# A change to a kernel

A Trainium2 kernel in raw Bass. Each change is traced through the code before it is run; then its result is given, and at the end why.

## The inputs

From the reference program:

~~~python
D_MODEL = 1024
BATCH = 1
SEQ = 1024
DEPTH = 1
CHUNK = 64
D_MIX = D_MODEL
D_CONV = D_MIX // 2
CONV_GROUPS = 8
CONV_WIDTH = 31
HEAD_DIM = 64
N_HEADS = (D_MIX - D_CONV) // HEAD_DIM
N_KV = 2
GROUP = N_HEADS // N_KV
WINDOW = 128
WINDOW_CHUNKS = WINDOW // CHUNK
IN_COLS = 2 * D_CONV + N_HEADS * HEAD_DIM + 2 * N_KV * HEAD_DIM
N_EXPERTS = 32
TOP_K = 4
D_FF = D_MODEL
SWIGLU_LIMIT = 7.0
SWIGLU_ALPHA = 1.702
EXPERT_BLOCK = 128
EPS = 1e-5
kernel_name = "hybrid_conformer_swa_sink_moe_block"
_drawn_inputs = setup_inputs
def setup_inputs(seed: int = 0) -> dict:
    key = jax.random.key(seed)
    ks = jax.random.split(key, 20)
    f32 = jnp.float32
    nrm = lambda k, shape, s: jax.random.normal(k, shape, f32) * s
    return {
        "x": nrm(ks[0], (BATCH, SEQ, D_MODEL), 1.0),
        "norm1_g": 1.0 + nrm(ks[1], (D_MODEL,), 0.02),
        "w_in": nrm(ks[2], (D_MODEL, IN_COLS), D_MODEL ** -0.5),
        "conv_w": nrm(ks[3], (CONV_WIDTH, D_CONV), CONV_WIDTH ** -0.5),
        "conv_b": nrm(ks[4], (D_CONV,), 0.02),
        "conv_ln_g": 1.0 + nrm(ks[5], (D_CONV,), 0.02),
        "conv_ln_b": nrm(ks[6], (D_CONV,), 0.02),
        "q_norm_g": 1.0 + nrm(ks[7], (HEAD_DIM,), 0.02),
        "k_norm_g": 1.0 + nrm(ks[8], (HEAD_DIM,), 0.02),
        "sinks": nrm(ks[9], (N_HEADS,), 1.0),
        "w_out": nrm(ks[10], (D_MIX, D_MODEL), D_MIX ** -0.5),
        "norm2_g": 1.0 + nrm(ks[11], (D_MODEL,), 0.02),
        "router_w": nrm(ks[12], (D_MODEL, N_EXPERTS), D_MODEL ** -0.5),
        "router_b": nrm(ks[13], (N_EXPERTS,), 0.01),
        "w1": nrm(ks[14], (N_EXPERTS, D_MODEL, 2 * D_FF), D_MODEL ** -0.5),
        "b1": nrm(ks[15], (N_EXPERTS, 2 * D_FF), 0.02),
        "w2": nrm(ks[16], (N_EXPERTS, D_FF, D_MODEL), D_FF ** -0.5),
        "b2": nrm(ks[17], (N_EXPERTS, D_MODEL), 0.02),
    }
def setup_inputs(seed=0):
    import zlib
    import numpy as np
    out = dict(_drawn_inputs(seed))
    spreads = {}
    factors = {'q_norm_g': 6.055, 'k_norm_g': 3.577, 'sinks': 4.121, 'b1': 5.498, 'b2': 6.289}
    for name, (base, spread) in spreads.items():
        noise = np.random.default_rng([zlib.crc32(name.encode()), seed]).standard_normal(out[name].shape)
        drawn = base * np.exp(spread * noise) if base else spread * noise
        out[name] = __import__('jax').numpy.asarray(drawn.astype(out[name].dtype))
    for name, factor in factors.items():
        out[name] = (out[name] * factor).astype(out[name].dtype)
    return out
~~~

## The kernel

This version passes the check below. Parts that the changes do not touch are left out, as marked.

~~~python
from contextlib import ExitStack
import numpy as np
import concourse.bass as bass
from concourse import mybir
P = 128
SEQ, D = 1024, 1024
NT = SEQ // P
KD = D // P
D_CONV, WIDTH = 512, 31
CT = D_CONV // P
PAD = WIDTH - 1
HD, NH, NKV = 64, 8, 2
GROUP = NH // NKV
QKV = NH * HD + 2 * NKV * HD
CHUNK = 64
WIN = 3 * CHUNK
NE, TOPK, FF = 32, 4, 1024
MT = FF // P
SLOTS = 256
WIDTHS = [128, 136, 144, 152, 176, 192, 256]
TQ = 64
QMAX = NE + SEQ * TOPK // SLOTS
QROW = D // 4 + NE
# ... lines 24 to 26 left out
HALF = 512
BANK_PAIRS = ((0, 2), (1, 3))
def hybrid_block(nc, x, norm1_g, w_in, conv_w, conv_b, conv_ln_g, conv_ln_b, q_norm_g, k_norm_g, sinks,
                 w_out, norm2_g, router_w, router_b, w1, b1, w2, b2, out):
    f32, bf16, i32, u32 = mybir.dt.float32, mybir.dt.bfloat16, mybir.dt.int32, mybir.dt.uint32
    ALU, ACT, AX = mybir.AluOpType, mybir.ActivationFunctionType, mybir.AxisListType
    ds = bass.ds
    x2 = x.rearrange("b s d -> (b s) d")
# ... lines 35 to 40 stand in the diff
            return ctx.enter_context(nc.sbuf_tensor(name, shape, dt))
        def sem(name):
            return ctx.enter_context(nc.semaphore(name))
        KW = 256
        arena = sb("arena", [P, 184 * KW + 192])
        def part(kib, *shape):
            at = int(kib * KW)
            n = int(np.prod(shape))
            flat = arena[:, at:at + n]
            if len(shape) == 1:
                return flat
            if len(shape) == 2:
                return flat.rearrange("p (a b) -> p a b", a=shape[0])
            return flat.rearrange("p (a b c) -> p a b c", a=shape[0], b=shape[1])
        w1_sb = part(0, KD, 2 * FF)
        w2_sb = part(64, MT, D)
        xT = part(96, KD, SLOTS)
        act = part(104, MT, SLOTS)
        yT = part(112, KD, SLOTS)
        g1 = part(120, 2, SLOTS)
        sg = part(122, 2, SLOTS)
        l1 = part(124, 2, SLOTS)
        tt = part(126, 2, SLOTS)
        gath = part(128, 2, ROW)
# ... lines 65 to 71 stand in the diff
        sq = part(2.5, QKV - NKV * HD)
        qn = part(5, GROUP + 1, NKV, HD)
        qT = part(7.5, GROUP, P)
        S = part(9.5, NH, WIN)
        prob = part(15.5, NH, SLOTS)
        PTc = part(23.5, NH, P)
        PTp = part(27.5, NH, CHUNK)
        w_qkv = part(32, KD, QKV)
        sigb = part(56, 2, HALF)
        valb = part(60, 2, HALF)
        w_cv = part(64, KD, 2 * D_CONV)
        w_o = part(64, KD, D)
        uT = part(96, KD, SEQ)
        hb = part(96, 4, D)
        vrow = part(112, 2, ROW)
        zT = part(128, CT, PAD + SEQ)
        sqT = part(56, CT, HALF)
        xh = part(128, 2, D)
        vT = part(136, KD, P)
        sqx = part(24, D)
# ... lines 92 to 100 left out
        b2_rows = part(160, D)
        ident = sb("ident", [P, P])
# ... lines 103 to 151 left out
        tabI = sb("tabI", [P, 3 * TQ + 4], i32)
# ... lines 153 to 155 left out
        idx_next = sb("idx_next", [P, 2], i32)
        first_rows = sb("first_rows", [2, 2], i32)
        idx_pass = sb("idx_pass", [P, 2], i32)
        idx_cur = sb("idx_cur", [P, 2], i32)
        gate_cur = sb("gate_cur", [P, 2])
        gsel = sb("gsel", [P, 2, 4])
        gate_pass = sb("gate_pass", [P, 2])
# ... lines 163 to 168 stand in the diff
        lnv = sb("lnv", [P, 2, NT // 2])
        lnr = sb("lnr", [P, 2, NT // 2])
        b1c = sb("b1c", [P, 2 * MT])
        G1, G2, CB, LG, LB, QG, KG, CW = 0, 8, 16, 20, 24, 28, 29, 32
        def col(c):
            return cols[:, c:c + 1]
        bank = [ctx.enter_context(nc.psum_tensor(f"bank{b}", [P, HALF], f32)) for b in range(8)]
        x_in = [sem(f"x_in{t}") for t in range(NT)]
        wcv_in, wqkv_in, wo_in = [sem(f"wcv_in{i}") for i in range(2)], sem("wqkv_in"), sem("wo_in")
        first_tap, gate_mm, val_mm, rden_ready, s_clear = (
            sem(n) for n in ("first_tap", "gate_mm", "val_mm", "rden_ready", "s_clear"))
        rows_in, small_in = sem("rows_in"), sem("small_in")
        xh_in = [sem(f"xh_in{i}") for i in range(2)]
        b2_in, ident_ready, consts = sem("b2_in"), sem("ident_ready"), sem("consts")
        cols_mm, cols_done, b1_mm, b1_done = sem("cols_mm"), sem("cols_done"), sem("b1_mm"), sem("b1_done")
        xsq, xss, xrs, u_ready = sem("xsq"), sem("xss"), sem("xrs"), sem("u_ready")
        ut_mm, ut_act, ut_dve = sem("ut_mm"), sem("ut_act"), sem("ut_dve")
        glu_mm, glu_ev, z_ready = sem("glu_mm"), sem("glu_ev"), sem("z_ready")
        q_mm, kv_mm, q_ev, kv_ev = sem("q_mm"), sem("kv_mm"), sem("q_ev"), sem("kv_ev")
        hss, hrs, qn_ready = sem("hss"), sem("hrs"), sem("qn_ready")
        qt_mm, qt_ev, s_mm, s_ev = sem("qt_mm"), sem("qt_ev"), sem("s_mm"), sem("s_ev")
        m_ready, e_ready, p_ready = sem("m_ready"), sem("e_ready"), sem("p_ready")
        pt_mm, pt_ev, o_mm, o_ev = sem("pt_mm"), sem("pt_ev"), sem("o_mm"), sem("o_ev")
        conv_done, mean_mm, cen_done, csq_done, var_mm = (sem(n) for n in (
            "conv_done", "mean_mm", "cen_done", "csq_done", "var_mm"))
        lvar, lrs, ln_mm, cn_done, mix_ready = (sem(n) for n in ("lvar", "lrs", "ln_mm", "cn_done", "mix_ready"))
        wo_mm, h_half, h_ready, h_sq, h_rs, v_ready = (sem(n) for n in (
            "wo_mm", "h_half", "h_ready", "h_sq", "h_rs", "v_ready"))
        vt_mm, vt_ev, lg_mm, lg_neg, eg_ready, gate_ready, mask_ready, lt_mm, lt_ev, fold_ready = (
            sem(n) for n in ("vt_mm", "vt_ev", "lg_mm", "lg_neg", "eg_ready", "gate_ready", "mask_ready", "lt_mm", "lt_ev",
                             "fold_ready"))
        y_ready = sem("y_ready")
        row_out = [sem(f"row_out{i}") for i in range(2)]
        h_out = [sem(f"h_out{i}") for i in range(4)]
        rank_mm, diag_ready, tab_mm, tab_ready = (sem(n) for n in ("rank_mm", "diag_ready", "tab_mm", "tab_ready"))
        w1_in = [sem(f"w1_in{c}") for c in range(2)]
        w2_in = [sem(f"w2_in{c}") for c in range(2)]
        oh_ready, idx_mm, idx_ready = sem("oh_ready"), sem("idx_mm"), sem("idx_ready")
        gath_in = [sem(f"gath_in{h}") for h in range(2)]
        first_tok_ready = sem("first_tok_ready")
        quad_in, g2_in, spots_ready, spread_mm, idx_q_ready = (sem(n) for n in (
            "quad_in", "g2_in", "spots_ready", "spread_mm", "idx_q_ready"))
        xt_mm, xt_ev, cur_ready = sem("xt_mm"), sem("xt_ev"), sem("cur_ready")
# ... lines 212 to 218 stand in the diff
        ATTN = range(NT)
        EARLY, UNITS = 2, 2 * CT
        def unit_of(s):
            return EARLY + s if EARLY + s < UNITS else None
        block = ctx.enter_context(nc.Block())
        def store_rows(sp, t):
            sp.wait_ge(h_ready, t + 1)
            sp.dma_start(out2[t * P:(t + 1) * P, :], hb[:, t % 4, :]).then_inc(h_out[t % 4], 16)
            sp.wait_ge(gate_ready, t + 1)
            sp.dma_start(rows_d[t * P:(t + 1) * P, :], vrow[:, t % 2, :]).then_inc(row_out[t % 2], 16)
        def expert(w, e):
            return w[e] if isinstance(e, int) else w[ds(e, 1), :, :].rearrange("e a b -> (e a) b")
        def load_w1(sp, c, e):
            src = expert(w1, e)
            for side in range(2):
                lo = side * FF + c * HALF
                sp.dma_start(w1_sb[:, :, lo:lo + HALF],
                             src[:, lo:lo + HALF].rearrange("(k p) n -> p k n", p=P)).then_inc(w1_in[c], 16)
        def load_w2(sp, c, e):
            src = expert(w2, e)
            sp.dma_start(w2_sb[:, :, c * HALF:(c + 1) * HALF],
                         src[:, c * HALF:(c + 1) * HALF].rearrange("(k p) n -> p k n", p=P)).then_inc(w2_in[c], 16)
# ... lines 241 to 246 stand in the diff
                return v.rearrange("(r c) -> r c", r=n)
            as_rows = [(rows30[0:8, :], rows(norm1_g, 8)), (rows30[8:16, :], rows(norm2_g, 8)),
                       (rows30[16:20, :], rows(conv_b, 4)), (rows30[20:24, :], rows(conv_ln_g, 4)),
                       (rows30[24:28, :], rows(conv_ln_b, 4)),
                       (rows30[28:29, 0:HD], rows(q_norm_g, 1)), (rows30[28:29, HD:P], rows(q_norm_g, 1)),
                       (rows30[29:30, 0:HD], rows(k_norm_g, 1)), (rows30[29:30, HD:P], rows(k_norm_g, 1)),
                       (rows_cw[0:WIDTH, :], conv_w)]
            assert len(as_rows) == N_ROWS
            for dst, src in as_rows:
                sp.dma_start(dst, src).then_inc(rows_in, 16)
            for t in range(NT):
                sp.dma_start(xin[:, t, :], x2[t * P:(t + 1) * P, :]).then_inc(x_in[t], 16)
            for i, (lo, n) in enumerate(((0, P), (P, D_CONV - P))):
                for side in range(2):
                    at = side * D_CONV + lo
# ... lines 262 to 266 left out
            for g in range(NKV):
                lo = D_CONV + g * GROUP * HD
                sp.dma_start(w_o[g * HD:(g + 1) * HD, CT:KD, :],
                             w_out[lo:lo + GROUP * HD, :].rearrange("(j p) n -> p j n", p=HD)).then_inc(wo_in, 16)
            sp.wait_ge(conv_done, 2)
            sp.dma_start(g2_row, norm2_g.rearrange("(o n) -> o n", o=1).to_broadcast([P, D])).then_inc(g2_in, 16)
# ... lines 273 to 293 left out
            load_b2(sp, 0)
            sp.wait_ge(tab_ready, 1)
            n_pass = sp.value_load(tabI[0:1, 3 * TQ:3 * TQ + 1], min_val=NE, max_val=QMAX)
            with sp.Fori(1, n_pass) as q:
                e = sp.value_load(tabI[0:1, ds(q, 1)], min_val=0, max_val=NE - 1)
# ... lines 299 to 308 stand in the diff
        def older_bank(s):
            return 5 if s == NT - 1 else 2
        def o_bank(s):
            return 4 if s == NT - 1 else 3
        def gather_first(pool):
            pool.wait_ge(idx_ready, 1)
            pool.sem_inc(pool_past, 1)
            for h in range(2):
                pool.indirect_dma_start(out=gath[:, h, :], out_offset=None, in_=rows_d,
                                        in_offset=bass.IndirectOffsetOnAxis(ap=idx_next[:, h:h + 1], axis=0)
                                        ).then_inc(gath_in[h], 16)
        def gather_quads(pool, groups):
            pool.sem_inc(pool_past, 1)
            for g in groups:
# ... lines 323 to 332 stand in the diff
            def link(ins):
                own[0] += 1
                ins.then_inc(pool_own, 1)
                pool.wait_ge(pool_own, own[0])
            def rsqrt_mean(dst, src, n, done):
                w = src.shape[-1]
                link(pool.tensor_scalar(src, src, 1.0 / n, EPS, ALU.mult, ALU.add))
                pool.tensor_tensor(dst, src, mhalf[:, 0:w], ALU.pow).then_inc(done, 1)
            link(pool.memset(ident[:], 0.0))
            link(pool.affine_select(out=ident[:], in_=ident[:], compare_op=ALU.not_equal, fill=1.0, base=0,
                                    pattern=[[-1, P]], channel_multiplier=1))
            pool.sem_inc(ident_ready, 1)
            link(pool.memset(mhalf[:, 0:16], -0.5))
            link(pool.memset(zT[:, :, 0:PAD], 0.0))
            for t in range(NT):
                pool.wait_ge(xss, t + 1)
                rsqrt_mean(rs[:, 0, t:t + 1], ss[:, 0, t:t + 1], D, xrs)
# ... lines 350 to 365 left out
            pool.sem_inc(consts, 1)
            def glu(i):
                pool.wait_ge(glu_ev, 2 * (i + 1))
                c, h = divmod(i, 2)
                pool.tensor_tensor(zT[:, c, PAD + h * HALF:PAD + (h + 1) * HALF], sigb[:, i % 2, :],
                                   valb[:, i % 2, :], ALU.mult).then_inc(z_ready, 1)
# ... lines 372 to 389 left out
            for t in range(NT):
                pool.wait_ge(h_sq, t + 1)
                rsqrt_mean(rs[:, 2, t:t + 1], ss[:, 2, t:t + 1], D, h_rs)
            for i in range(2):
                pool.wait_ge(row_out[i], 16 * (NT // 2))
            gather_first(pool)
            for i in range(4):
                pool.wait_ge(h_out[i], 16 * (NT // 4))
# ... lines 398 to 423 stand in the diff
            def sigmoids():
                for m in range(MT):
                    a.wait_ge(g1_ready, q8 + m + 1)
# ... lines 427 to 466 stand in the diff
            def link(ins):
                own[0] += 1
                ins.then_inc(act_own, 1)
                a.wait_ge(act_own, own[0])
            def rows(v, n):
                return v.rearrange("(r c) -> r c", r=n)
            small = [(rows_b1, b1.rearrange("e (m c) -> (e m) c", c=P).rearrange("(g r) c -> r g c", r=P)),
                     (rw[:], router_w.rearrange("(k p) e -> p k e", p=P)),
                     (sink[:], rows(sinks, 1).to_broadcast([P, NH])),
                     (rb[:], rows(router_b, 1).to_broadcast([P, NE]))]
# ... lines 477 to 482 left out
            def take_uT(g):
                h, k = divmod(g, KD)
# ... lines 485 to 489 left out
            for dst, src in small:
                a.dma_start(dst, src).then_inc(small_in, 16)
# ... lines 492 to 498 left out
            def take_gate(i, src):
                if i >= 2:
                    a.wait_ge(z_ready, i - 1)
                a.activation(sigb[:, i % 2, :], src[:], ACT.Sigmoid).then_inc(glu_ev, 1)
            def take_val(i, src):
                a.activation(valb[:, i % 2, :], src[:], ACT.Copy).then_inc(glu_ev, 1)
            def tap_zero(i):
                c, h = divmod(i, 2)
                a.wait_ge(z_ready, i + 1)
                a.activation(cT[:, c, h * HALF:(h + 1) * HALF], zT[:, c, h * HALF:(h + 1) * HALF], ACT.Identity,
                             scale=col(CW + c * WIDTH), bias=col(CB + c)).then_inc(first_tap, 1)
# ... lines 510 to 514 left out
            def take_q(s):
                a.wait_ge(q_mm, s + 1)
                a.activation(qs[:, 0:HALF], bank[4][:], ACT.Copy)
                a.activation(sq[:, 0:HALF], bank[4][:], ACT.Square).then_inc(q_ev, 1)
            def take_kv(s):
# ... lines 520 to 524 left out
                a.activation(vv[:, s, :], bank[5][:, P:2 * P], ACT.Copy).then_inc(kv_ev, 1)
# ... lines 526 to 530 left out
            def take_scores(s):
# ... lines 532 to 535 left out
                lo = CHUNK if s == 0 else 0
                for n, b in enumerate(BANK_PAIRS[0] + BANK_PAIRS[1]):
                    a.wait_ge(s_mm, 4 * s + n + 1)
                    src = bank[b][:, 0:2 * WIN].rearrange("p (h w) -> p h w", h=2)
                    a.activation(S[0:CHUNK, 2 * b:2 * b + 2, lo:2 * CHUNK], src[0:CHUNK, :, lo:2 * CHUNK], ACT.Copy,
                                 scale=HD ** -0.5)
                    a.activation(S[CHUNK:P, 2 * b:2 * b + 2, CHUNK:], src[CHUNK:P, :, CHUNK:], ACT.Copy,
                                 scale=HD ** -0.5).then_inc(s_ev, 1)
# ... lines 544 to 558 left out
            def take_PT(s):
                for g in range(NKV):
                    a.wait_ge(pt_mm, 3 * s + g + 1)
                    a.activation(PTc[:, g * GROUP:(g + 1) * GROUP, :],
                                 bank[g][:].rearrange("p (j q) -> p j q", j=GROUP), ACT.Copy).then_inc(pt_ev, 1)
# ... lines 564 to 570 left out
            def squares(h):
                if h == 1:
                    a.wait_ge(var_mm, 1)
                for c in range(CT):
                    a.wait_ge(cen_done, CT * h + c + 1)
                    a.activation(sqT[:, c, :], cT[:, c, h * HALF:(h + 1) * HALF], ACT.Square).then_inc(csq_done, 1)
            def swish(h):
                for c in range(CT):
                    a.wait_ge(cn_done, CT * h + c + 1)
                    src = cT[:, c, h * HALF:(h + 1) * HALF]
                    a.activation(src, src, ACT.Silu, bias=col(LB + c), scale=col(LG + c)).then_inc(mix_ready, 1)
# ... lines 582 to 622 left out
            def take_vT(t, sides=(0, 1)):
                if t >= 1:
                    a.wait_ge(lt_mm, t)
                for b in sides:
                    a.wait_ge(vt_mm, 2 * t + b + 1)
                    a.activation(vT[:, 4 * b:4 * b + 4, :], bank[4 + b][:].rearrange("p (k q) -> p k q", k=4),
                                 ACT.Copy).then_inc(vt_ev, 1)
            def take_lT(t):
                a.wait_ge(lt_mm, t + 1)
                a.activation(lgT[:], bank[6][:, 0:P], ACT.Copy).then_inc(lt_ev, 1)
            def gate_exp(t):
                a.wait_ge(lg_neg, t + 1)
                a.activation(eg[:], lg[:], ACT.Exp, bias=gs[:, 0:1]).then_inc(eg_ready, 1)
# ... lines 636 to 655 left out
            for h in range(2):
                a.wait_ge(gath_in[h], 16)
                a.activation(first_tok[:, h, :].rearrange("p (k q r) -> p q k r", k=KD, q=4),
                             gath[:, h, :].rearrange("p (q c) -> p q c", q=4)[:, :, 0:D // 4]
                             .rearrange("p q (k r) -> p q k r", k=KD), ACT.Copy
                             ).then_inc(first_tok_ready, 1)
            for i in range(2):
                a.wait_ge(h_out[i], 16 * (NT // 4))
            for i in range(4):
                a.wait_ge(xt_mm, i + 1)
                for k in (2 * i, 2 * i + 1):
# ... lines 667 to 672 stand in the diff
                over = a.value_load(tabI[0:1, ds(q + 64, 1)])
                act_pass(a, q, over)
        OWN = 32
        def take_codes(v):
            return v.tensor_copy(idf[:], bank[6][:, 0:4])
        def take_idx(v, dst):
            codes = idf[:].rearrange("p (h c) -> p c h", c=2)
            return v.scalar_tensor_tensor(dst, codes[:, 0], float(P), codes[:, 1], ALU.mult, ALU.add)
        def dve_pass(v, q, e, e_next, prep, one_hots):
            q8 = v.snap(q * 8)
            q32 = v.snap(q * OWN)
            own = [0]
            def link(ins):
                own[0] += 1
                ins.then_inc(dve_loop, 1)
                v.wait_ge(dve_loop, q32 + own[0])
            link(v.tensor_copy(b1c[:], b1T[:, ds(e * (2 * MT), 2 * MT)]))
            def hidden_a(m):
                r = m % 2
                if m >= 2:
                    v.wait_ge(act_ready, q8 + (m - 1))
                v.wait_ge(hid_mm, q8 + m + 1)
                v.tensor_scalar(g1[:, r, :], bank[r][:, 0:SLOTS], b1c[:, m:m + 1], LIMIT, ALU.add, ALU.min
                                ).then_inc(g1_ready, 1)
                v.tensor_scalar(l1[:, r, :], bank[r][:, SLOTS:], b1c[:, MT + m:MT + m + 1], LIMIT + 1.0,
                                ALU.add, ALU.min).then_inc(hid_free, 1)
            def hidden_b(m):
                r = m % 2
                v.wait_ge(sg_ready, q8 + m + 1)
                own[0] += 1
                v.tensor_tensor(tt[:, r, :], g1[:, r, :], sg[:, r, :], ALU.mult).then_inc(dve_loop, 1)
                v.wait_ge(dve_loop, q32 + own[0])
                v.sem_inc(sg_free, 1)
                v.scalar_tensor_tensor(act[:, m, :], l1[:, r, :], 1.0 - LIMIT, tt[:, r, :], ALU.max, ALU.mult
                                       ).then_inc(act_ready, 1)
            link(prep(rank[:, :, ds(e_next, 1)].rearrange("p t o -> p (t o)"), baseB[:, ds(q + 1, 1)]))
            one_hots()
            hidden_a(0)
            for m in range(1, MT):
                hidden_a(m)
                if m < MT - 1:
                    hidden_b(m - 1)
                if m == MT - 2:
                    hidden_b(m)
                if m == 2:
                    v.wait_ge(idx_mm, q + 2)
                    link(take_codes(v))
                    link(take_idx(v, idxf[:]))
                    link(v.tensor_copy(idx_pass[:], idx_next[:]))
                    v.tensor_copy(idx_next[:], idxf[:]).then_inc(idx_ready, 1)
# ... lines 723 to 738 stand in the diff
                if g % 2 == 1:
# ... lines 740 to 754 stand in the diff
            own = [0]
            def link(ins):
                own[0] += 1
                ins.then_inc(dve_own, 1)
                v.wait_ge(dve_own, own[0])
# ... lines 760 to 762 left out
            def norm_x(t):
                v.wait_ge(xrs, t + 1)
                v.tensor_scalar(xin[:, t, :], xin[:, t, :], rs[:, 0, t:t + 1], None, ALU.mult).then_inc(u_ready, 1)
            def take_uT(g):
                h, k = divmod(g, KD)
                v.wait_ge(ut_mm, g + 1)
                v.tensor_scalar(uT[:, k, h * HALF:(h + 1) * HALF], bank[7][:], col(G1 + k), None, ALU.mult
# ... lines 770 to 796 left out
            v.tensor_scalar_add(b1v[:, :, MT:], b1v[:, :, MT:], 1.0).then_inc(b1_done, 1)
# ... lines 798 to 804 left out
            def tap(c, lo, hi, j):
                v.wait_ge(first_tap, 2 * c + hi)
                lo, n = lo * HALF, (hi - lo) * HALF
# ... lines 808 to 810 left out
                if c == CT - 1 and j == WIDTH - 1:
                    v.sem_inc(conv_done, 1)
# ... lines 813 to 817 left out
            def norm_qk(s, blocks):
# ... lines 819 to 829 left out
                v.tensor_tensor(qn[:, GROUP], qs[:, HALF:HALF + P].rearrange("p (g d) -> p g d", g=NKV),
                                r[:, NH:10].unsqueeze(2).to_broadcast([P, NKV, HD]), ALU.mult).then_inc(qn_ready, 1)
# ... lines 832 to 849 left out
            def rescale(h):
                v.wait_ge(ln_mm, h + 1)
                v.wait_ge(cen_done, CT * (h + 1))
                for c in range(CT):
                    t_ = cT[:, c, h * HALF:(h + 1) * HALF]
                    v.tensor_tensor(t_, t_, bank[4][:], ALU.mult).then_inc(cn_done, 1)
# ... lines 856 to 883 left out
            def residual(t, sides=(0, 1)):
# ... lines 885 to 887 left out
                for b in sides:
                    v.wait_ge(wo_mm, 2 * t + b + 1)
                    v.tensor_tensor(hb[:, t % 4, b * HALF:(b + 1) * HALF], bank[mixed_bank(t) + b][:],
                                    xh[:, t % 2, b * HALF:(b + 1) * HALF], ALU.add).then_inc(h_ready if b else h_half, 1)
            def norm_v(t):
# ... lines 893 to 897 left out
                src = hb[:, t % 4, :].rearrange("p (k q r) -> p q k r", k=KD, q=4)
# ... lines 899 to 903 left out
            def route(t):
# ... lines 905 to 921 left out
                v.tensor_scalar(vrow[:, t % 2, :].rearrange("p (q c) -> p q c", q=4)[:, :, D // 4:],
                                gg[:].unsqueeze(1).to_broadcast([P, 4, NE]), gs[:, 2:3], None, ALU.mult).then_inc(gate_ready, 1)
# ... lines 924 to 957 left out
            take_idx(v, idx_next[:]).then_inc(idx_ready, 1)
# ... lines 959 to 977 left out
            link(v.tensor_reduce(t1(OWN_KEY), hits, AX.X, ALU.add))
            v.tensor_scalar(t1(OWN_CIRC), t1(OWN_KEY), qcol[:], 1.0 / P, ALU.subtract, ALU.mult)
            link(v.tensor_scalar(hits, keys, t1(OWN_KEY), None, ALU.is_lt))
            link(v.tensor_reduce(t1(AT), hits, AX.X, ALU.add))
            link(v.tensor_scalar(hits, circ, t1(OWN_CIRC), None, ALU.is_equal))
            v.tensor_reduce(t1(RUN), hits, AX.X, ALU.add)
            link(v.tensor_tensor(t1(WRAP), t1(OWN_CIRC), tier[:, 0:1], ALU.add))
            link(v.scalar_tensor_tensor(t1(PACK), t1(WRAP), float(P), t1(RUN), ALU.mult, ALU.add))
            link(v.tensor_scalar(t1(TIER), t1(WRAP), float(len(WIDTHS)), -float(len(WIDTHS)), ALU.is_ge, ALU.mult))
            link(v.tensor_tensor(t1(TIER), t1(TIER), t1(WRAP), ALU.add))
            link(v.tensor_scalar(place[:], iota_c[:, 0:TQ], t1(AT), None, ALU.is_equal))
            for i, c in enumerate((EXPERT, TIER, PACK, BASE)):
                last = v.tensor_scalar(diag[:, i * TQ:(i + 1) * TQ], place[:], t1(c), None, ALU.mult)
            last.then_inc(diag_ready, 1)
            v.wait_ge(tab_mm, 1)
            v.tensor_copy(tabI[:, 0:3 * TQ], bank[1][:, 0:3 * TQ])
            v.tensor_copy(baseB[:], bank[1][:, 3 * TQ:4 * TQ])
            v.tensor_scalar(tabI[:, 3 * TQ + 1:3 * TQ + 2], wraps[:], 0.0, 1.0, ALU.is_gt, ALU.add)
            v.tensor_scalar(tabI[:, 3 * TQ:3 * TQ + 1], dead[:], -1.0, float(P), ALU.mult, ALU.add).then_inc(tab_ready, 1)
# ... lines 997 to 1002 stand in the diff
            link(v.tensor_tensor(rka[:], rka[:], nE[:].unsqueeze(1).to_broadcast([P, NT, NE]), ALU.add))
# ... lines 1004 to 1009 stand in the diff
            n_pass = v.value_load(tabI[0:1, 3 * TQ:3 * TQ + 1], min_val=NE, max_val=QMAX)
            with v.Fori(0, n_pass) as q:
                e = v.value_load(tabI[0:1, ds(q, 1)])
                e_next = v.value_load(tabI[0:1, ds(q + 1, 1)])
                dve_pass(v, q, e, e_next, prep, one_hots)
        def pe_pass(pe, q, n, slots_to_tokens):
            mm = pe.matmul
            q2, q4, q8 = pe.snap(q * 2), pe.snap(q * 4 + 4), pe.snap(q * 8)
            q16, q32 = pe.snap(q * 16 + 16), pe.snap(q * 32 + 32)
            for m in range(MT):
                if m % 4 == 0:
                    pe.wait_ge(w1_in[m // 4], q32)
                pe.wait_ge(hid_free, q8 + m + 1)
                for side in range(2):
                    lo = side * FF + m * P
                    for k in range(KD):
                        if m == 0 and side == 0 and k == 0:
                            pe.wait_ge(xt_ev, q4)
                        last = mm(bank[m % 2][:, side * SLOTS:side * SLOTS + n],
                                  w1_sb[:, k, lo:lo + P], xT[:, k, 0:n],
                                  start=k == 0, stop=k == KD - 1)
                last.then_inc(hid_mm, 1)
# ... lines 1032 to 1064 stand in the diff
                    pe.wait_ge(yt_ev, q2)
                for m in ms:
                    if b == 0:
                        pe.wait_ge(act_ready, q8 + m + 1)
                    last = mm(bank[4 + b][:], act[:, m, 0:P], w2_sb[:, m, b * HALF:(b + 1) * HALF],
                              start=m == 0, stop=m == MT - 1)
                if MT - 1 in ms:
                    last.then_inc(yt_mm, 1)
            if n == P:
                down_rows(0, range(MT))
                down_rows(1, range(MT))
                return
            down(0, range(MT - 1))
# ... lines 1078 to 1090 stand in the diff
            pe.wait_ge(ident_ready, 1)
            pe.wait_ge(rows_in, 16 * N_ROWS)
            pe.transpose(bank[4][:, 0:30], rows30[0:30, :], ident[0:30, 0:30])
            for c in range(CT):
                last = pe.transpose(bank[4][:, CW + c * WIDTH:CW + (c + 1) * WIDTH], rows_cw[0:WIDTH, c * P:(c + 1) * P],
                                    ident[0:WIDTH, 0:WIDTH])
            last.then_inc(cols_mm, 1)
            def trans_u(h):
                pe.wait_ge(u_ready, 4 * (h + 1))
                for g in range(h * KD, (h + 1) * KD):
                    if g >= 2:
                        pe.wait_ge(ut_act if g % 2 == 0 else ut_dve, g // 2)
                    for t in range(4):
                        last = pe.transpose(bank[6 + g % 2][:, t * P:(t + 1) * P],
                                            xin[:, 4 * h + t, (g % KD) * P:(g % KD + 1) * P], ident[:])
                    last.then_inc(ut_mm, 1)
            def gated(i, side, dst):
                c, h = divmod(i, 2)
                lo = side * D_CONV + c * P
# ... lines 1110 to 1113 left out
            for i in range(EARLY):
# ... lines 1115 to 1122 left out
                pe.wait_ge(ut_act, KD // 2 * (i + 1))
                pe.wait_ge(ut_dve, KD // 2 * (i + 1))
# ... lines 1125 to 1155 left out
            def trans_q(s):
# ... lines 1157 to 1164 left out
                pe.transpose(bank[7][:, 0:P], flat[:, GROUP, :], ident[:]).then_inc(qt_mm, 1)
# ... lines 1166 to 1207 left out
            def out_half(t, part_, sides=(0, 1), ins=range(CT)):
# ... lines 1209 to 1221 left out
                for b in sides:
                    for i in ins:
                        src = (aT if part_ == 0 else cT)[:, i, t * P:(t + 1) * P]
# ... lines 1225 to 1293 left out
            def fold_logits(u):
                pe.wait_ge(lt_ev, u + 1)
                mm(bank[6][:, P:P + NE], lgT[:], fold[:], start=True, stop=True).then_inc(lg_mm, 1)
# ... lines 1297 to 1378 left out
            def first_x(i, h):
                if i >= 2 and h == 0:
                    pe.wait_ge(xt_ev, i - 1)
                for k in (2 * i, 2 * i + 1):
                    at = (k % 2) * SLOTS + h * P
                    last = pe.transpose(bank[6 + i % 2][:, at:at + P], first_tok[:, h, k * P:(k + 1) * P], ident[:])
                if h == 1:
                    last.then_inc(xt_mm, 1)
            for h in range(2):
                pe.wait_ge(first_tok_ready, h + 1)
                for i in range(2):
                    first_x(i, h)
                if h == 0:
                    keep_busy(3)
                    pe.wait_ge(diag_ready, 1)
                    mm(bank[1][:, 0:4 * TQ], ones_f[:], diag[:], start=True, stop=True).then_inc(tab_mm, 1)
# ... lines 1395 to 1400 stand in the diff
            done = pe.alloc_register("passes_done")
            pe.reg_mov(done, 0)
            with pe.Fori(0, n_laps) as lap:
                lap_base = pe.snap(lap * (len(WIDTHS) * P))
                def passes(length, n):
                    with pe.Fori(0, length):
                        q = pe.snap(done, min_val=0, max_val=QMAX - 1)
                        pe_pass(pe, q, n, slots_to_tokens)
                        pe.reg_add(done, done, 1)
                for i, n in enumerate(WIDTHS):
                    first = pe.snap(done, min_val=0, max_val=QMAX)
                    entry = pe.value_load(tabI[0:1, ds(first + 2 * TQ, 1)])
                    entry = pe.snap(entry - lap_base)
# ... lines 1414 to 1419 stand in the diff
    import concourse.bacc as bacc
    from concourse.bass_utils import run_bass_kernel_spmd
    nc = bacc.Bacc("TRN2", target_bir_lowering=False, num_devices=1)
    arrays, args = {}, []
    for name in _INS:
        a = np.ascontiguousarray(inputs[name])
        arrays[f"in_{name}"] = a
        args.append(nc.dram_tensor(f"in_{name}", a.shape, mybir.dt.from_np(a.dtype), kind="ExternalInput").ap())
    out = nc.dram_tensor("out", (1, SEQ, D), mybir.dt.float32, kind="ExternalOutput").ap()
# ... lines 1429 to 1431 left out
~~~

## The check

Each version is built for the chip and then run in the instruction-level simulator with its race detector on. The run must end, and the outputs must be finite and agree with the reference within bounds. A version can fail by a data race, a semaphore race, a deadlock, NaN or inf, wrong values, a read of memory that it has not written, or a refusal by the build. The simulator fills memory that was never written with NaN and refuses most reads of bytes that still belong to an earlier tile. The race detector takes semaphore waits and drains, with what follows from them, as order. Queue order serves between TensorE's matmuls and transposes, except in the row-tile case below; on another engine it does not order a compute instruction's write after an earlier compute instruction's read, whatever the distance. It also counts as data races, when nothing orders them, two engines on one PSUM bank and 32-partition quadrant, reads included; two matmuls from different row tiles of one tiling mode into one bank and quadrant; and two Pool instructions in which different Q7 cores both read or both write the same 16 partitions, the cores being counted from each operand's start partition. A wait on an engine's compute instruction covers its earlier compute instructions. Most reads of SBUF or PSUM bytes last written under another tensor's name are refused, padding included.

## Change 1, to the kernel above

~~~diff
--- before.py
+++ after.py
@@ -35,6 +35,7 @@
     out2 = out.rearrange("b s d -> (b s) d")
     rows_d = nc.dram_tensor("token_rows", [SEQ, ROW], f32, kind="Internal").ap()
     quads_d = rows_d.rearrange("s (q c) -> (s q) c", q=4)
+    out_quads = out2.rearrange("s (q c) -> (s q) c", q=4)
     with ExitStack() as ctx:
         ctx.enter_context(nc.allow_non_contiguous_dma(reason="small constants"))
         def sb(name, shape, dt=f32):
@@ -65,7 +66,9 @@
         gath_q = part(128, 8, QROW)
         first_tok = part(120, 2, D)
         g2_row = part(140, D)
-        ytok = part(144.5, 2, D)
+        y_quads = part(144.5, 8, D // 4)
+        y_turned = part(164.5, 8, D // 4)
+        ytok = part(172.5, D)
         zeros = part(140, D)[0:2, :]
         onehot = part(152.5, 1024).bitcast(bf16).rearrange("p (t s) -> p t s", t=NT)
         qs = part(0, QKV - NKV * HD)
@@ -163,6 +166,11 @@
         idxf = sb("idxf", [P, 2])
         spots = sb("spots", [P, 2, 4])
         idx_q = sb("idx_q", [P, 8], i32)
+        idx_q_pass = sb("idx_q_pass", [P, 8], i32)
+        idx_q_cur = sb("idx_q_cur", [P, 8], i32)
+        gate_q_pass = sb("gate_q_pass", [P, 8])
+        gate_q_cur = sb("gate_q_cur", [P, 8])
+        b2c = sb("b2c", [P, KD])
         copies = sb("copies", [P, P])
         quad = sb("quad", [P, 4])
         quad_id = sb("quad_id", [P, 1])
@@ -212,7 +220,8 @@
         hid_mm, hid_free, g1_ready, sg_ready, sg_free, act_ready = (sem(n) for n in (
             "hid_mm", "hid_free", "g1_ready", "sg_ready", "sg_free", "act_ready"))
         y_mm, yT_ev, yt_mm, yt_ev = sem("y_mm"), sem("yT_ev"), sem("yt_mm"), sem("yt_ev")
-        added = [sem(f"added{i}") for i in range(2)]
+        added, landed, turned, quads_ready, b2c_in = (sem(n) for n in (
+            "added", "landed", "turned", "quads_ready", "b2c_in"))
         pool_past = sem("pool_past")
         dve_own, act_own, pool_own, dve_loop = sem("dve_own"), sem("act_own"), sem("pool_own"), sem("dve_loop")
         N_ROWS, N_SMALL = 10, 4
@@ -241,6 +250,7 @@
         def load_b2(sp, e):
             src = b2[e:e + 1, :] if isinstance(e, int) else b2[ds(e, 1), :]
             sp.dma_start(b2_rows, src.to_broadcast([P, D])).then_inc(b2_in, 16)
+            sp.dma_start(b2c[:], src.rearrange("o (p d) -> (o p) d", d=KD)).then_inc(b2c_in, 16)
         @block.sync
         def _(sp):
             def rows(v, n):
@@ -299,10 +309,11 @@
                 for c in range(2):
                     sp.wait_ge(hid_mm, q * MT + (4 * c + 4 - MT))
                     load_w1(sp, c, e)
+                sp.wait_ge(y_mm, q * KD)
                 for c in range(2):
-                    sp.wait_ge(y_mm, q * KD + (4 * c + 4 - KD))
                     load_w2(sp, c, e)
                 sp.wait_ge(y_ready, q)
+                sp.wait_ge(b2c_in, q * 16)
                 load_b2(sp, e)
         def mixed_bank(t):
             return 6 if t == 0 else 2 * (t % 2)
@@ -323,10 +334,16 @@
                 pool.indirect_dma_start(out=gath_q[:, g, :], out_offset=None, in_=quads_d,
                                         in_offset=bass.IndirectOffsetOnAxis(ap=idx_q[:, g:g + 1], axis=0)
                                         ).then_inc(quad_in, 16)
-        def add_rows(pool, h, rows):
-            n = rows.shape[0]
-            pool.indirect_dma_start(out=out2, out_offset=bass.IndirectOffsetOnAxis(ap=idx_cur[0:n, h:h + 1], axis=0),
-                                    in_=rows, in_offset=None, compute_op=ALU.add).then_inc(added[h], 16)
+        def add_rows(pool):
+            pool.sem_inc(pool_past, 1)
+            pool.indirect_dma_start(out=out2, out_offset=bass.IndirectOffsetOnAxis(ap=idx_cur[:, 0:1], axis=0),
+                                    in_=ytok, in_offset=None, compute_op=ALU.add).then_inc(added, 16)
+        def add_quads(pool, groups):
+            pool.sem_inc(pool_past, 1)
+            for g in groups:
+                pool.indirect_dma_start(out=out_quads,
+                                        out_offset=bass.IndirectOffsetOnAxis(ap=idx_q_cur[:, g:g + 1], axis=0),
+                                        in_=y_quads[:, g, :], in_offset=None, compute_op=ALU.add).then_inc(added, 16)
         @block.gpsimd
         def _(pool):
             own = [0]
@@ -398,26 +415,31 @@
             link(pool.memset(zeros, 0.0))
             for i in range(2):
                 pool.indirect_dma_start(out=out2, out_offset=bass.IndirectOffsetOnAxis(ap=first_rows[:, i:i + 1], axis=0),
-                                        in_=zeros, in_offset=None, compute_op=ALU.add).then_inc(added[i], 16)
+                                        in_=zeros, in_offset=None, compute_op=ALU.add).then_inc(added, 16)
             pool.wait_ge(tab_ready, 1)
             n_pass = pool.value_load(tabI[0:1, 3 * TQ:3 * TQ + 1], min_val=NE, max_val=QMAX)
+            sent = pool.alloc_register("sent")
+            pool.reg_mov(sent, 32)
             with pool.Fori(0, n_pass) as q:
+                pool.wait_ge(added, pool.snap(sent, min_val=32, max_val=32 + 128 * QMAX))
+                pool.sem_inc(landed, 1)
                 over = pool.value_load(tabI[0:1, ds(q + TQ, 1)])
                 pool.wait_ge(idx_q_ready, q + 1)
                 for i in range(4):
                     pool.wait_ge(hid_mm, q * 8 + 5 + i)
                     gather_quads(pool, (2 * i, 2 * i + 1))
-                pool.wait_ge(y_ready, q + 1)
-                for i in range(2):
-                    pool.wait_ge(added[i], q * 16 + 16)
-                pool.sem_inc(pool_past, 1)
-                add_rows(pool, 0, ytok[:, 0, :])
                 with pool.If(over < 1):
-                    add_rows(pool, 1, zeros)
+                    pool.wait_ge(y_ready, q + 1)
+                    add_rows(pool)
+                    pool.reg_add(sent, sent, 16)
                 with pool.Else():
-                    add_rows(pool, 1, ytok[:, 1, :])
-            for i in range(2):
-                pool.wait_ge(added[i], n_pass * 16 + 16)
+                    for i in range(4):
+                        pool.wait_ge(quads_ready, q * 4 + (i + 2))
+                        if i >= 1:
+                            pool.wait_ge(hid_mm, q * 8 + (8 + i))
+                        add_quads(pool, (2 * i, 2 * i + 1))
+                    pool.reg_add(sent, sent, 128)
+            pool.wait_ge(added, pool.snap(sent, min_val=32, max_val=32 + 128 * QMAX))
         def act_pass(a, q, over):
             q8 = a.snap(q * 8)
             q2 = a.snap(q * 2)
@@ -427,40 +449,40 @@
                     a.wait_ge(sg_free, q8 + m + 1)
                     a.activation(sg[:, m % 2, :], g1[:, m % 2, :], ACT.Sigmoid, scale=ALPHA).then_inc(sg_ready, 1)
             def take_yT(d):
+                if d == 0:
+                    a.wait_ge(b2c_in, q * 16 + 16)
+                    a.wait_ge(turned, q + 1)
                 a.wait_ge(y_mm, q8 + d + 1)
-                a.activation(yT[:, d, :], bank[2 + d % 2][:, 0:SLOTS], ACT.Copy).then_inc(yT_ev, 1)
-            def take_y(b):
-                a.wait_ge(yt_mm, q2 + b + 1)
-                if b == 0:
-                    a.wait_ge(cur_ready, q + 1)
-                    for i in range(2):
-                        a.wait_ge(added[i], q * 16 + 16)
-                lo = b * HALF
-                a.activation(ytok[:, 0, lo:lo + HALF], bank[4 + b][:], ACT.Copy, scale=gate_cur[:, 0:1])
-                a.activation(ytok[:, 1, lo:lo + HALF], bank[7][:], ACT.Copy, scale=gate_cur[:, 1:2]
-                             ).then_inc(yt_ev, 1)
+                a.activation(yT[:, d, :], bank[2 + d % 2][:, 0:SLOTS], ACT.Identity, bias=b2c[:, d:d + 1]).then_inc(yT_ev, 1)
+            def weigh_quads():
+                a.wait_ge(cur_ready, q + 1)
+                a.wait_ge(turned, q + 2)
+                for g in range(8):
+                    last = a.activation(y_quads[:, g, :].rearrange("p (i d) -> p d i", d=KD),
+                                        y_turned[:, g, :].rearrange("p (d i) -> p d i", d=KD), ACT.Copy,
+                                        scale=gate_q_cur[:, g:g + 1])
+                    if g % 2 == 1:
+                        last.then_inc(quads_ready, 1)
             def take_rows(b):
                 a.wait_ge(yt_mm, q2 + b + 1)
                 a.sem_inc(y_mm, KD // 2)
                 if b == 0:
                     a.wait_ge(cur_ready, q + 1)
-                    for i in range(2):
-                        a.wait_ge(added[i], q * 16 + 16)
-                a.activation(ytok[:, 0, b * HALF:(b + 1) * HALF], bank[4 + b][:], ACT.Copy,
+                a.activation(ytok[:, b * HALF:(b + 1) * HALF], bank[4 + b][:], ACT.Copy,
                              scale=gate_cur[:, 0:1]).then_inc(yt_ev, 1)
-                a.sem_inc(yT_ev, KD // 2)
             with a.If(over < 1):
+                a.sem_inc(yT_ev, KD)
                 sigmoids()
                 take_rows(0)
                 take_rows(1)
+                a.sem_inc(quads_ready, 4)
             with a.Else():
+                a.sem_inc(yt_mm, 2)
+                a.sem_inc(yt_ev, 2)
                 sigmoids()
-                for d in range(6):
+                for d in range(KD):
                     take_yT(d)
-                take_y(0)
-                take_yT(6)
-                take_yT(7)
-                take_y(1)
+                weigh_quads()
         @block.scalar
         def _(a):
             own = [0]
@@ -667,6 +689,7 @@
                     last = a.activation(xT[:, k, :], bank[6 + i % 2][:, (k % 2) * SLOTS:(k % 2 + 1) * SLOTS], ACT.Copy)
                 last.then_inc(xt_ev, 1)
             a.sem_inc(yT_ev, 2)
+            a.sem_inc(quads_ready, 1)
             a.wait_ge(tab_ready, 1)
             n_pass = a.value_load(tabI[0:1, 3 * TQ:3 * TQ + 1], min_val=NE, max_val=QMAX)
             with a.Fori(0, n_pass) as q:
@@ -723,16 +746,24 @@
                     v.tensor_tensor(spots[:], idxf[:].unsqueeze(2).to_broadcast([P, 2, 4]),
                                     quad[:].unsqueeze(1).to_broadcast([P, 2, 4]), ALU.mult).then_inc(spots_ready, 1)
                 if m == 3:
-                    v.wait_ge(spread_mm, q + 1)
+                    v.wait_ge(spread_mm, q + 2)
+                    link(v.tensor_copy(idx_q_pass[:], idx_q[:]))
                     v.tensor_scalar(idx_q[:], bank[6][:, 16:24], 4.0, quad_id[:], ALU.mult, ALU.add
                                     ).then_inc(idx_q_ready, 1)
-                if m == 4:
-                    for i in range(2):
-                        v.wait_ge(added[i], q * 16 + 16)
+                if m == 6:
+                    v.wait_ge(landed, q + 1)
                     v.tensor_copy(idx_cur[:], idx_pass[:])
+                    v.tensor_copy(idx_q_cur[:], idx_q_pass[:])
+                    v.tensor_copy(gate_q_cur[:], gate_q_pass[:])
                     link(v.tensor_copy(gate_cur[:], gate_pass[:]))
                     v.sem_inc(cur_ready, 1)
             hidden_b(MT - 1)
+            def turn_y(d):
+                v.wait_ge(yT_ev, q8 + d + 3)
+                return v.transpose(y_turned[:, :, d * 32:(d + 1) * 32], yT[:, d, :].rearrange("p (g r) -> p g r", r=32))
+            v.wait_ge(quads_ready, q * 4 + 1)
+            for d in range(KD // 2):
+                turn_y(d)
             v.wait_ge(quad_in, q * 128 + 128)
             for g in range(8):
                 ins = v.transpose(xT[:, :, g * 32:(g + 1) * 32], gath_q[:, g, 0:D // 4].rearrange("p (k r) -> p k r", k=KD))
@@ -740,15 +771,18 @@
                     ins.then_inc(xt_ev, 1)
             link(v.tensor_tensor(gsel[:], gath_q[:, :, ds(e_next + D // 4, 1)].rearrange("p (h g) o -> p h (g o)", h=2),
                                  quad[:].unsqueeze(1).to_broadcast([P, 2, 4]), ALU.mult))
-            link(v.tensor_reduce(gate_pass[:], gsel[:], AX.X, ALU.add))
+            v.tensor_reduce(gate_pass[:], gsel[:], AX.X, ALU.add)
+            link(v.tensor_copy(gate_q_pass[:], gath_q[:, :, ds(e_next + D // 4, 1)].rearrange("p g o -> p (g o)")))
             v.sem_inc(dve_loop, OWN - own[0])
+            for d in range(KD // 2, KD):
+                last = turn_y(d)
+            last.then_inc(turned, 1)
             v.wait_ge(b2_in, q * 16 + 16)
             for b in range(2):
                 v.wait_ge(yt_ev, q * 2 + b + 1)
-                for h in range(2):
-                    y = ytok[:, h, b * HALF:(b + 1) * HALF]
-                    last = v.scalar_tensor_tensor(y, b2_rows[:, b * HALF:(b + 1) * HALF], gate_cur[:, h:h + 1], y,
-                                                  ALU.mult, ALU.add)
+                y = ytok[:, b * HALF:(b + 1) * HALF]
+                last = v.scalar_tensor_tensor(y, b2_rows[:, b * HALF:(b + 1) * HALF], gate_cur[:, 0:1], y,
+                                              ALU.mult, ALU.add)
             last.then_inc(y_ready, 1)
         @block.vector
         def _(v):
@@ -997,6 +1031,12 @@
             for h in range(2):
                 v.wait_ge(gath_in[h], 16)
             link(v.tensor_copy(gate_pass[:], gath[:, :, D // 4:D // 4 + 1].rearrange("p h o -> p (h o)")))
+            link(take_idx(v, idxf[:]))
+            v.tensor_tensor(spots[:], idxf[:].unsqueeze(2).to_broadcast([P, 2, 4]),
+                            quad[:].unsqueeze(1).to_broadcast([P, 2, 4]), ALU.mult)
+            v.tensor_tensor(gsel[:], gate_pass[:].unsqueeze(2).to_broadcast([P, 2, 4]),
+                            quad[:].unsqueeze(1).to_broadcast([P, 2, 4]), ALU.mult).then_inc(spots_ready, 1)
+            v.sem_inc(turned, 1)
             v.sem_inc(hid_free, 2)
             v.sem_inc(sg_free, 2)
             link(v.tensor_tensor(rka[:], tokid[:].unsqueeze(2).to_broadcast([P, NT, NE]), pos[:], ALU.subtract))
@@ -1004,6 +1044,9 @@
             link(v.tensor_tensor(rkd[:], pos[:], rka[:], ALU.subtract))
             link(v.tensor_tensor(rkd[:], rkd[:], Mf[:], ALU.mult))
             link(v.tensor_tensor(rank[:], rka[:], rkd[:], ALU.add))
+            v.wait_ge(spread_mm, 1)
+            v.tensor_copy(gate_q_pass[:], bank[3][:, 8:16])
+            link(v.tensor_scalar(idx_q[:], bank[3][:, 0:8], 4.0, quad_id[:], ALU.mult, ALU.add))
             for i in range(4):
                 v.wait_ge(h_out[i], 16 * (NT // 4))
             v.wait_ge(tab_ready, 1)
@@ -1032,33 +1075,23 @@
                 if m == 1:
                     slots_to_tokens(q + 2)
                 if m == 3:
-                    pe.wait_ge(spots_ready, q + 1)
+                    pe.wait_ge(spots_ready, q + 2)
                     mm(bank[6][:, 16:24], copies[:], spots[:].rearrange("p h g -> p (h g)"), start=True,
                        stop=True).then_inc(spread_mm, 1)
             def down(d, ms):
                 if 0 in ms:
-                    if d % 4 == 0:
-                        pe.wait_ge(w2_in[d // 4], q16)
+                    if d == 0:
+                        for c in range(2):
+                            pe.wait_ge(w2_in[c], q16)
                     pe.wait_ge(yT_ev, q8 + d + 1)
                 for m in ms:
                     if d == 0 or (d == 1 and m == MT - 1):
                         pe.wait_ge(act_ready, q8 + m + 1)
                     last = mm(bank[2 + d % 2][:, 0:n],
-                              w2_sb[:, m, d * P:(d + 1) * P], act[:, m, 0:n],
+                              w2_sb[:, m, :].rearrange("p (c d) -> p d c", d=KD)[:, d, :], act[:, m, 0:n],
                               start=m == 0, stop=m == MT - 1)
                 if MT - 1 in ms:
                     last.then_inc(y_mm, 1)
-            def trans_y(d):
-                pe.wait_ge(yT_ev, q8 + d + 3)
-                if d == 0:
-                    pe.wait_ge(yt_ev, q2)
-                if d == 4:
-                    pe.wait_ge(yt_ev, q2 + 1)
-                c = (d % 4) * P
-                pe.transpose(bank[4 + d // 4][:, c:c + P], yT[:, d, 0:P], ident[:])
-                last = pe.transpose(bank[7][:, c:c + P], yT[:, d, P:], ident[:])
-                if d % 4 == 3:
-                    last.then_inc(yt_mm, 1)
             def down_rows(b, ms):
                 if 0 in ms:
                     pe.wait_ge(w2_in[b], q16)
@@ -1078,13 +1111,8 @@
             down(1, range(MT - 1))
             down(0, [MT - 1])
             down(1, [MT - 1])
-            for d in range(2, 6):
+            for d in range(2, KD):
                 down(d, range(MT))
-                trans_y(d - 2)
-            down(6, range(MT))
-            down(7, range(MT))
-            for d in range(4, KD):
-                trans_y(d)
         @block.tensor
         def _(pe):
             mm = pe.matmul
@@ -1395,6 +1423,10 @@
             for h in range(2):
                 first_x(2, h)
             pe.wait_ge(tab_ready, 1)
+            pe.wait_ge(spots_ready, 1)
+            for i, src in enumerate((spots, gsel)):
+                last = mm(bank[3][:, 8 * i:8 * i + 8], copies[:], src[:].rearrange("p h g -> p (h g)"), start=True, stop=True)
+            last.then_inc(spread_mm, 1)
             n_laps = pe.value_load(tabI[0:1, 3 * TQ + 1:3 * TQ + 2], min_val=1, max_val=2)
             for h in range(2):
                 first_x(3, h)
@@ -1414,6 +1446,7 @@
                     with pe.If(entry < (i + 1) * P):
                         length = pe.snap(entry - i * P, min_val=1, max_val=QMAX)
                         passes(length, n)
+            pe.sem_inc(hid_mm, 4)
 _INS = ["x", "norm1_g", "w_in", "conv_w", "conv_b", "conv_ln_g", "conv_ln_b", "q_norm_g", "k_norm_g", "sinks",
         "w_out", "norm2_g", "router_w", "router_b", "w1", "b1", "w2", "b2"]
 def kernel(**inputs):
~~~

### Trace

1. Hunks in order.
- `out_quads`: a DRAM view of `out` with rows of 256 columns.
- Arena: `y_quads` at 144.5–152.5 KiB, `y_turned` at 164.5–172.5, `ytok` shrunk to 172.5–176.5.
- New tensors `idx_q_pass`, `idx_q_cur`, `gate_q_pass`, `gate_q_cur`, `b2c`.
- Semaphores: one `added` in place of two; new `landed`, `turned`, `quads_ready`, `b2c_in`.
- Sync: `load_b2` also loads `b2c`; both w2 halves wait `y_mm >= 8q`.
- Pool: `add_rows` and `add_quads`, register `sent`, `landed`.
- ACT: `take_yT` adds the bias; `weigh_quads`; bulk `sem_inc` on `yT_ev`, `yt_mm`, `yt_ev`, `quads_ready`.
- DVE: `idx_q` runs one pass ahead; `turn_y`; the bias addition covers a single `ytok`.
- DVE and PE prologue: `spots` and `gsel` spread through bank 3.
- PE: `trans_y` goes, w2 columns are strided by 8, and a final `sem_inc(hid_mm, 4)` comes in.

2. Do the layouts agree? Down projection `d` takes w2 columns 8c+d, so `yT[p,d,s]` is y[s, 8p+d]. A 32x32 block transpose gives `y_turned[32Q+r, g, 32d+i]` = y[32g+r, 256Q+8i+d]. `weigh_quads` stores it at column 8i+d, which is quarter Q of token slot 32g+r. `idx_q` is 4*token + `quad_id`, and `out_quads` splits rows as `(q c)`. `b2c[p,d]` is b2[8p+d]. Values agree.

3. Space: 8*256*4 = 8 KiB per quad buffer. 152.5 meets `onehot`, `b2_rows` ends at 164, and 176.5 lies below the arena end of 184.75. The arena names in left-out lines cannot be checked. In a narrow pass `turn_y` reads stale `yT` (112–120 KiB); `vrow` (112–121) was written there under the same arena name.

4. Prologue spread. DVE increments `spots_ready` to 1 after `spots` and `gsel`; PE waits for 1, writes bank 3 columns 0–15, and increments `spread_mm` to 1; DVE waits for 1 and reads. In pass q, DVE's m == 2 brings `spots_ready` to q+2, PE waits q+2, and `spread_mm` reaches q+2, which DVE awaits. Could PE overwrite bank 3 before DVE reads it? `down(1)` follows `down(0)`, which waits `act_ready` from DVE's pass, later on DVE than the linked read. Ordered. The code that fills `copies` and `quad` is left out.

5. Index rotation. At m == 3 `idx_q_pass` takes `idx_q` under `link` before the overwrite. Earlier gathers with `idx_q` are covered by `quad_in >= 128q + 128` at the end of the preceding pass. At m == 6 the `_cur` copies wait `landed >= q+1`.

6. `added` and `sent`. Start: two zero additions give 32, and `sent` = 32. A narrow pass adds 16, a wide one 8*16 = 128. Pool waits for the total of everything issued, so intermediate counts from several DMAs cannot meet it. `landed` follows that wait, so `idx_cur`, `ytok` and `y_quads` are rewritten only after the additions finish.

7. Deadlock in Pool's `hid_mm >= 8q+11`? It needs PE at m = 2 of pass q+1. The gathers of pass q precede the additions, so `xt_ev` comes; DVE's `hidden_a(0)` of q+1 needs no `landed`, which is asked only at m == 6. In the last pass the final four increments supply 8n+3. The cycle does not form.

8. `yT_ev` and `turned`. In a wide pass ACT waits `turned >= q+1` before the first `yT` write and `turned >= q+2` before weighing. DVE's `turn_y(7)` waits `yT_ev >= 8q+10`, the full count. So the next narrow pass's early `a.sem_inc(yT_ev, KD)` comes after all eight activations have completed.

9. `quads_ready`: start 1, plus 4 per pass. DVE's wait for 4q+1 covers all weighing of pass q-1. A narrow pass adds 4 only after `take_rows`, whose `cur_ready` wait and DVE's use of `sg_ready` put earlier ACT work first. Pool's waits for 4q+2 to 4q+5 finish before `landed` of the next pass allows further increments.

10. `yt_mm`: in a wide pass ACT itself adds 2, in a narrow one PE adds 2. ACT has consumed PE's increments before any later pass, and PE's next narrow additions need sigmoids issued after ACT's increment. Ordered.

11. `yt_ev`: a narrow pass increments by activations, `scale=gate_cur[:, 0:1]).then_inc(yt_ev, 1)`. A wide pass now starts with `a.sem_inc(yt_ev, 2)`. Can that increment reach a waiter of the preceding pass? Take narrow pass q-1 = 4 followed by wide pass q = 5.
- Before pass 4 the value is 8. `take_rows(0)` brings 9 on completion.
- `take_rows(1)` waits only for `yt_mm >= 10`, then dispatches a 512-column activation that will bring 10.
- Next on ACT come `a.sem_inc(quads_ready, 4)`, the loop branch, the two loads of `tabI` values, the `If`, `a.sem_inc(yt_mm, 2)`, and `a.sem_inc(yt_ev, 2)`. No wait stands among the printed lines there.
- DVE, still in pass 4, waits `yt_ev >= 4*2 + 2` = 10 before it reads `ytok[:, 512:1024]`.
- With half 1 still in flight, 9 + 2 = 11 satisfies that wait.

12. Does a bare increment stand for completion of earlier ACT work? The Trainium skill, in its page on PSUM, states that a sequencer-only instruction waits only for dispatch of earlier ones, so a trailing increment is no completion signal. The code respects this elsewhere: `link(v.tensor_copy(gate_cur[:], ...))` waits before `v.sem_inc(cur_ready, 1)`. The activation of 512 columns out of PSUM lasts several hundred ns. Nothing printed closes the gap.

13. Was it so before? The removed wide path incremented `yt_ev` from the activations in `take_y`, after sigmoids and `yt_mm` waits, so the count could not run ahead. The inputs route 4096 choices over 32 experts, an average of 128, so narrow passes followed by wide ones are expected, with widths taken in ascending order within each lap over `WIDTHS`.

14. Consequence: the wait for 2q can be met by either the activation's increment or the bare one, and DVE may then read and rewrite `ytok` half 1 against ACT's write. Wide-to-narrow is safe, as the narrow increments follow sigmoids of that pass.

15. Other new operands: the stationary operand steps 8 elements on one partition set, the bias is a `[P,1]` column, and indirect additions name distinct tokens per group by the rank scheme. `b2c` is reloaded after `y_ready >= q`, past every `take_yT`.

16. Weighing: the layouts, counts and cycles hold. The one open place is `a.sem_inc(yt_ev, 2)` at the head of a wide pass, which can meet DVE's wait of the preceding narrow pass. It is a semaphore fault with a data race on `ytok` behind it. It would be harmless only if a bare increment is treated as covering earlier ACT work. The forecast is a semaphore race at the first narrow-to-wide change.

Verdict before the run: it fails with a semaphore race (chance of passing: 42 in 100).

### Result

The version failed with a semaphore race.

~~~text
SemaphoreRace: DVE (I-3010) waits for semaphore $220 yt_ev >= 35, which can be met by Activation (I-1296) (incremented it to 35) and also by Activation (I-1305) (incremented it to 38): on hardware the wait may pass after either.
~~~

## Trying a fix

Steps 11 and 12 found it. `yt_ev >= 35` is DVE's first-half wait in narrow pass 17. `take_rows(0)` brings 35; the bare `a.sem_inc(yt_ev, 2)` of wide pass 18 brings 38. It must follow a wait on DVE's pass 18, which `sigmoids()` supplies.

~~~diff
--- before.py
+++ after.py
@@ -479,6 +479,6 @@
             with a.Else():
                 a.sem_inc(yt_mm, 2)
+                sigmoids()
                 a.sem_inc(yt_ev, 2)
-                sigmoids()
                 for d in range(KD):
                     take_yT(d)
~~~

`sigmoids()` waits for `g1_ready` counts that DVE gives only after both `yt_ev` waits of the preceding pass, so the increment comes after them. Totals stay at two per pass. No cycle forms, since the sigmoids need no `yt_ev` count of their own wide pass. The bare increments of `yT_ev`, `yt_mm` and `quads_ready` seem ordered. The remaining risk is a fault inside the wide path, which the first stop may have hidden. Chance of passing: 76 in 100.

The patched version passed the check.

The pass confirms that two counts behind `sigmoids()` end the race; the patched version was not run on a chip. It cures the fault. The cause's "It must follow a wait on DVE's pass 18" is too strong: a wait for completion of the `take_rows` activations would also do.

## Why change 1 failed

The deciding rule comes from the Trainium skill's PSUM page: a sequencer-only increment follows the dispatch of earlier instructions, not their completion. Before the change `take_y` gave these counts from activations issued behind that pass's sigmoid waits.

A chip is exposed too: DVE could update `ytok` in place while the activation still writes it, more likely in the second half; how often was not measured.

The trace in hindsight. Steps 11 and 12 decided it: the bare increment at the head of a wide pass, and its lack of completion meaning. Step 11 worked b = 1 in pass 4; the message names b = 0 in pass 17, with the same mechanism.

One detail of step 11 is false: "the two loads of `tabI` values". The printed loop body has one, `over = a.value_load(...)`. Step 5 also gives the preceding pass's count one pass too high: with q the pass at hand, as in its `landed >= q+1`, that pass ends on `quad_in >= 128q`; its conclusion stands.

The result settles step 16's doubt: the checker does not let the bare increment cover the activations. Step 3's `vrow` extent rests on the left-out `ROW`. The `ytok` race in step 14 is gone in the patched version, where the wide pass's counts follow DVE's waits.

To carry over. Where a branch replaces activations' completion increments by a bare `sem_inc` to keep a per-pass count, and the previous pass's counts came from activations, check that a wait or an explicit drain before it proves either that the previous pass's waiter on that semaphore has already passed or that the increments it counts have completed.
